# A change to a kernel

A Trainium2 kernel in Tile for eight cores. Each change is traced through the code before it is run; then its result is given, and at the end why.

## The inputs

From the reference program:

~~~python
D_MODEL = 1024
BATCH = 1
SEQ = 128
DEPTH = 4
DEC_BATCH = 1
DEC_SEQ = 512
PAST_LEN = 128
GRID_W = 64
N_MIXERS = 3
N_HEADS = 16
N_KV_HEADS = 4
HEAD_DIM = D_MODEL // N_HEADS
Q_PER_KV = N_HEADS // N_KV_HEADS
QKV_DIM = (N_HEADS + 2 * N_KV_HEADS) * HEAD_DIM
WINDOW = 128
BLOCK = 128
ROPE_THETA = 10000.0
POOL_WINDOWS = (2, 4, 8, 16)
N_POOL_GROUPS = 4
POOL_GROUP_DIM = D_MODEL // N_POOL_GROUPS
N_FFT_GROUPS = 4
FFT_GROUP_DIM = D_MODEL // N_FFT_GROUPS
D_FF = ((8 * D_MODEL // 3 + 127) // 128) * 128
CONV_W = 3
EPS = 1e-6
NEG_INF = -1e30
N_ATTN_LAYERS = (DEPTH + 2) // 3
N_POOL_LAYERS = (DEPTH + 1) // 3
N_FFT_LAYERS = DEPTH // 3
kernel_name = 'hybrid_diffusion_prefix_trunk_step'
_drawn_inputs = setup_float32
def setup_float32(seed: int = 0) -> dict:
    key = jax.random.key(0)
    ks = jax.random.split(key, 24)
    def nrm(k, shape, scale=1.0):
        return jax.random.normal(k, shape, jnp.float32) * scale
    cache_shape = (DEC_BATCH, N_ATTN_LAYERS, PAST_LEN, N_KV_HEADS, HEAD_DIM)
    return {
        'x_prompt': nrm(ks[0], (BATCH, SEQ, D_MODEL)),
        'x_sample': nrm(ks[1], (DEC_BATCH, DEC_SEQ, D_MODEL)),
        'cache_k': nrm(ks[2], cache_shape),
        'cache_v': nrm(ks[3], cache_shape),
        'c': nrm(ks[4], (DEC_BATCH, D_MODEL)),
        'c_ctx': nrm(ks[5], (D_MODEL,)),
        'norm_mix': 1.0 + nrm(ks[6], (DEPTH, D_MODEL), 0.1),
        'norm_ffn': 1.0 + nrm(ks[7], (DEPTH, D_MODEL), 0.1),
        'ada_w': nrm(ks[8], (DEPTH, D_MODEL, 6 * D_MODEL), 0.5 * D_MODEL ** -0.5),
        'ada_b': nrm(ks[9], (DEPTH, 6 * D_MODEL), 0.02),
        'attn_w_qkv': nrm(ks[10], (N_ATTN_LAYERS, D_MODEL, QKV_DIM), D_MODEL ** -0.5),
        'attn_q_norm': 1.0 + nrm(ks[11], (N_ATTN_LAYERS, HEAD_DIM), 0.1),
        'attn_k_norm': 1.0 + nrm(ks[12], (N_ATTN_LAYERS, HEAD_DIM), 0.1),
        'attn_sink': nrm(ks[13], (N_ATTN_LAYERS, N_HEADS)),
        'attn_w_o': nrm(ks[14], (N_ATTN_LAYERS, N_HEADS * HEAD_DIM, D_MODEL), (N_HEADS * HEAD_DIM) ** -0.5),
        'pool_w': nrm(ks[15], (N_POOL_LAYERS, N_POOL_GROUPS, POOL_GROUP_DIM, POOL_GROUP_DIM), POOL_GROUP_DIM ** -0.5),
        'pool_scale': 1.0 + nrm(ks[16], (N_POOL_LAYERS, D_MODEL), 0.1),
        'fnet_w': nrm(ks[17], (N_FFT_LAYERS, D_MODEL, D_MODEL), D_MODEL ** -0.5),
        'ffn_w_in': nrm(ks[18], (DEPTH, D_MODEL, 2 * D_FF), D_MODEL ** -0.5),
        'ffn_conv_w': nrm(ks[19], (DEPTH, CONV_W, 2 * D_FF), CONV_W ** -0.5),
        'ffn_conv_b': nrm(ks[20], (DEPTH, 2 * D_FF), 0.02),
        'ffn_w_out': nrm(ks[21], (DEPTH, D_FF, D_MODEL), D_FF ** -0.5),
    }
def setup_float32(seed=0):
    import zlib
    import numpy as np
    out = dict(_drawn_inputs(seed))
    spreads = {}
    factors = {'cache_k': 3.174, 'attn_q_norm': 8.0, 'attn_sink': 8.0, 'ffn_conv_b': 5.079}
    for name, (base, spread) in spreads.items():
        noise = np.random.default_rng([zlib.crc32(name.encode()), seed]).standard_normal(out[name].shape)
        drawn = base * np.exp(spread * noise) if base else spread * noise
        out[name] = __import__('jax').numpy.asarray(drawn.astype(out[name].dtype))
    for name, factor in factors.items():
        out[name] = (out[name] * factor).astype(out[name].dtype)
    return out
def setup_inputs():
    return {k: jnp.asarray(v).astype(jnp.bfloat16) for k, v in setup_float32(0).items()}
~~~

## The kernel

This version passes the check below.

~~~python
import math
import numpy as np
import ml_dtypes
from concourse import mybir, bass
M8 = ("core_a", "core_b", "hbm")
ALU = mybir.AluOpType
ACT = mybir.ActivationFunctionType
AX = mybir.AxisListType
BF = mybir.dt.bfloat16
F32 = mybir.dt.float32
I32 = mybir.dt.int32
EPS = 1e-6
P = 128
CH = [(256, 0), (256, 0), (128, 1)]
KIND = [0, 1, 2, 0]
def input_shard_spec():
    return {
        "x_prompt": (None, None, M8),
        "x_sample": (None, None, M8),
        "norm_mix": (None, M8),
        "norm_ffn": (None, M8),
        "ada_w": (None, None, M8),
        "ada_b": (None, M8),
        "attn_w_o": (None, None, M8),
        "pool_w": (None, ("core_a", "core_b"), None, "hbm"),
        "pool_scale": (None, M8),
        "fnet_w": (None, None, M8),
        "ffn_w_out": (None, M8, None),
    }
def _bf(a):
    return np.ascontiguousarray(np.asarray(a, np.float32).astype(ml_dtypes.bfloat16))
def _tables():
    t = {}
    i = np.arange(128)
    masks = np.zeros((128, 2, 128), np.float32)
    masks[:, 0, :] = np.where(i[None, :] >= i[:, None], 0.0, -1e30)
    masks[:, 1, :] = np.where(i[None, :] <= i[:, None], 0.0, -1e30)
    t["masks"] = _bf(masks)
    half = 32
    inv = 1.0 / (10000.0 ** (np.arange(0, half, 2, dtype=np.float32) / half))
    tok = np.arange(512)
    ar = (tok // 64).astype(np.float32)[:, None] * inv
    ac = (tok % 64).astype(np.float32)[:, None] * inv
    cos = np.concatenate([np.cos(ar), np.cos(ar), np.cos(ac), np.cos(ac)], 1)
    sin = np.concatenate([-np.sin(ar), np.sin(ar), -np.sin(ac), np.sin(ac)], 1)
    rope = np.tile(np.stack([cos, sin], 0).reshape(2, 4, 128, 1, 64), (1, 1, 1, 3, 1))
    t["rope"] = _bf(rope.transpose(2, 0, 1, 3, 4).reshape(128, 2, 768))
    def pool(L, win):
        lo = win // 2
        hi = win - lo - 1
        m = np.zeros((L, L), np.float64)
        for o in range(L):
            s, e = max(o - lo, 0), min(o + hi + 1, L)
            m[s:e, o] = 1.0 / (e - s)
            m[o, o] -= 1.0
        return m
    pm = []
    for core in range(8):
        win = (2, 4, 8, 16)[core // 2]
        a = pool(512, win).reshape(4, 128, 512).transpose(1, 0, 2).reshape(128, 2048)
        pm.append(np.concatenate([a, pool(128, win)], 1))
    t["pm"] = _bf(np.concatenate(pm, 0))
    oh = np.zeros((8, 128, 8), np.float32)
    for core in range(8):
        for k in range(8):
            oh[core, :, k] = 1.0 if k // 2 == core // 2 else 0.0
    t["onehot"] = oh.reshape(1024, 8)
    def dft(L, s):
        a = 2 * np.pi * ((np.arange(L)[:, None] * np.arange(L)[None, :]) % L) / L
        return np.cos(a) * s, np.sin(a) * s
    c, s = dft(512, 1 / math.sqrt(512 * 256))
    a = np.stack([c, -s], 1).reshape(4, 128, 2, 512).transpose(1, 0, 2, 3).reshape(128, -1)
    c, s = dft(128, 1 / math.sqrt(128 * 256))
    b = np.stack([c, -s], 1).reshape(128, -1)
    t["dftL"] = _bf(np.concatenate([a, b], 1))
    c, s = dft(256, 1.0)
    t["dftD"] = _bf(np.stack([c, s], 1).reshape(2, 128, 2, 256).transpose(1, 0, 2, 3).reshape(128, -1))
    t["ident"] = _bf(np.eye(128))
    t["identf"] = np.eye(128, dtype=np.float32)
    return t
def kernel(tc, ins, outs):
    nc = tc.nc
    V, S, G, T, SP = nc.vector, nc.scalar, nc.gpsimd, nc.tensor, nc.sync
    groups = [list(range(8))]
    tabs = {k: nc.inline_tensor(v, name="tab_" + k) for k, v in _tables().items()}
    pid = SP.partition_id()
    pidv = V.partition_id()
    import contextlib
    st = contextlib.ExitStack()
    with st:
        cp = st.enter_context(tc.sbuf_pool(name="const", bufs=1))
        wp = st.enter_context(tc.sbuf_pool(name="wts", bufs=2))
        kp = st.enter_context(tc.sbuf_pool(name="work", bufs=2))
        sp = st.enter_context(tc.sbuf_pool(name="small", bufs=2))
        pp = st.enter_context(tc.psum_pool(name="psum", bufs=1))
        def ps(shape, dt, tag, bufs):
            return pp.tile(shape, dt, name="ps_" + tag, tag=tag, bufs=bufs)
        def after(inst, mark):
            if mark is not None:
                tc.add_manual_dep(inst.ins, mark.ins.name, mybir.DependencyInfo(mybir.DependencyClass.Sync, mybir.DependencyReason.DATA), reason="pace loads")
        def load(out, in_, mark=None):
            after(SP.dma_start(out=out, in_=in_), mark)
        ident = cp.tile([P, P], BF, name="ident")
        S.dma_start(out=ident[:], in_=tabs["ident"][:, :])
        rows = cp.tile([64, P], BF, name="rows")
        V.memset(rows[:], 0.0)
        S.dma_start(out=rows[0:8, :], in_=ins["c"].rearrange("b (k p) -> (b k) p", p=P))
        S.dma_start(out=rows[8:16, :], in_=ins["c_ctx"].rearrange("(k p) -> k p", p=P))
        S.dma_start(out=rows[16:40, :], in_=ins["ada_b"].rearrange("l (t p) -> (l t) p", p=P))
        S.dma_start(out=rows[40:44, :], in_=ins["norm_mix"][:, :])
        S.dma_start(out=rows[44:48, :], in_=ins["norm_ffn"][:, :])
        S.dma_start(out=rows[48:49, :], in_=ins["pool_scale"][:, :])
        adaw = {}
        def load_ada(l, mark=None):
            t = wp.tile([P, 8, 768], BF, name="adaw", tag="adaw", bufs=1)
            src = ins["ada_w"][l].rearrange("(k p) c -> p k c", p=P)
            for h in range(2):
                load(t[:, 4 * h:4 * h + 4], src[:, 4 * h:4 * h + 4], mark)
            adaw[l] = t
        load_ada(0)
        xin = cp.tile([P, 5, P], BF, name="xin")
        load(xin[:, 0:4, :], ins["x_sample"][0].rearrange("(t p) c -> p t c", p=P))
        load(xin[:, 4, :], ins["x_prompt"][0])
        wqkv = {}
        wo = {}
        def load_qkv(j, mark=None):
            t = cp.tile([P, 8, 256], BF, name=f"wqkv{j}")
            src = ins["attn_w_qkv"][j].rearrange("(k p) c -> p k c", p=P)
            load(t[:, :, 0:128], src[:, :, bass.ds(pid * 128, 128)], mark)
            load(t[:, :, 128:192], src[:, :, bass.ds((pid // 2) * 64 + 1024, 64)], mark)
            load(t[:, :, 192:256], src[:, :, bass.ds((pid // 2) * 64 + 1280, 64)], mark)
            wqkv[j] = t
        def load_wo(j, mark=None):
            t = cp.tile([P, 8, P], BF, name=f"wo{j}")
            load(t[:], ins["attn_w_o"][j].rearrange("(k p) c -> p k c", p=P), mark)
            wo[j] = t
        load_qkv(0)
        masks = cp.tile([P, 2, P], BF, name="masks")
        rope = kp.tile([P, 2, 768], BF, name="rope", tag="us", bufs=1)
        identf = cp.tile([P, P], F32, name="identf")
        sink = cp.tile([P, 2, 16], BF, name="sink")
        gqk = cp.tile([P, 2, 2, 64], BF, name="gqk")
        ckin = cp.tile([P, 2, 2, 64], BF, name="ckin")
        cv = cp.tile([P, 2, 64], BF, name="cv")
        cw = cp.tile([32, 384], BF, name="cw")
        V.memset(cw[:], 0.0)
        def load_small(mark):
            load(gqk[:, :, 0, :], ins["attn_q_norm"].rearrange("j d -> (j d)").partition_broadcast(P).rearrange("p (j d) -> p j d", j=2), mark)
            load(gqk[:, :, 1, :], ins["attn_k_norm"].rearrange("j d -> (j d)").partition_broadcast(P).rearrange("p (j d) -> p j d", j=2), mark)
            load(rope[:], tabs["rope"][:, :, :], mark)
            load(sink[:], ins["attn_sink"].rearrange("j h -> (j h)").partition_broadcast(P).rearrange("p (j h) -> p j h", j=2), mark)
            load(masks[:], tabs["masks"][:, :, :], mark)
            for j in range(2):
                load(ckin[:, j, 0, :].unsqueeze(1), ins["cache_k"][0, j][:, bass.ds(pid // 2, 1), :], mark)
                load(cv[:, j, :].unsqueeze(1), ins["cache_v"][0, j][:, bass.ds(pid // 2, 1), :], mark)
            load(identf[:], tabs["identf"][:, :], mark)
        def load_conv(mark):
            for h in range(2):
                load(cw[12 * h:12 * h + 12, 0:352], ins["ffn_conv_w"].rearrange("l t c -> (l t) c")[:, bass.ds(pid * 352 + 2816 * h, 352)], mark)
                load(cw[24 + 4 * h:28 + 4 * h, 0:352], ins["ffn_conv_b"][:, bass.ds(pid * 352 + 2816 * h, 352)], mark)
        win, wout = {}, {}
        def load_ffn(l, mark=None):
            a = wp.tile([P, 8, 2, 384], BF, name="win", tag="win")
            G.memset(a[:, :, :, 352:384], 0.0)
            src = ins["ffn_w_in"][l].rearrange("(k p) c -> p k c", p=P)
            for h in range(2):
                load(a[:, :, h, 0:352], src[:, :, bass.ds(pid * 352 + 2816 * h, 352)], mark)
            b = wp.tile([P, 3, 1024], BF, name="wout", tag="wout")
            load(b[:, 0:2, :], ins["ffn_w_out"][l][0:256].rearrange("(k p) c -> p k c", p=P), mark)
            load(b[0:96, 2, :], ins["ffn_w_out"][l][256:352], mark)
            win[l] = a
            wout[l] = b
        pw = cp.tile([P, 2, P], BF, name="pw")
        onehot = cp.tile([P, 8], F32, name="onehot")
        pm = cp.tile([P, 2048 + 128], BF, name="pm")
        Wp = cp.tile([P, 8, P], BF, name="Wp")
        def load_pool(mark):
            load(pw[:], ins["pool_w"][0, 0].rearrange("(k p) c -> p k c", p=P), mark)
            load(onehot[:], tabs["onehot"][bass.ds(pid * 128, 128), :], mark)
            load(pm[:], tabs["pm"][bass.ds(pid * 128, 128), :], mark)
            for k in range(8):
                G.tensor_scalar(out=Wp[:, k, :], in0=pw[:, k % 2, :], scalar1=onehot[:, k:k + 1], scalar2=None, op0=ALU.mult)
        fw = cp.tile([P, 8, P], BF, name="fw")
        dftD = cp.tile([P, 2, 2, 256], BF, name="dftD")
        dftL = cp.tile([P, 4096 + 256], BF, name="dftL")
        def load_fft(mark):
            load(fw[:], ins["fnet_w"][0].rearrange("(k p) c -> p k c", p=P), mark)
            load(dftD[:].rearrange("p a b c -> p (a b c)"), tabs["dftD"][:, :], mark)
            load(dftL[:, 0:2048], tabs["dftL"][:, 0:2048], mark)
            load(dftL[:, 2048:], tabs["dftL"][:, 2048:], mark)
        ones = cp.tile([P, 1], BF, name="ones")
        V.memset(ones[:], 1.0)
        onesb = cp.tile([P, P], BF, name="onesb")
        V.memset(onesb[:], 1.0)
        NT = [n // P for n, _ in CH]
        WID = [n + 2 * (n // P) for n, _ in CH]
        Hb = [[cp.tile([P, 8, WID[c] // 2], F32, name=f"H{g}_{c}") for c in range(3)] for g in range(2)]
        Ob = [cp.tile([P, 8, CH[c][0]], BF, name=f"O{c}") for c in range(3)]
        Zb = [cp.tile([P, 8, CH[c][0]], BF, name=f"Z{c}") for c in range(3)]
        Mb = cp.tile([P, 4, 8, 12], F32, name="Mb")
        KV = [cp.tile([P, 8, 128], BF, name=f"KV{j}") for j in range(2)]
        nsem = 4 + 3 * 8 + 3 * 2 + 3 * 4 + 2 + 5
        shared = [b[:] for g in Hb for b in g] + [b[:] for b in Ob + Zb + KV] + [Mb[:]]
        cc = st.enter_context(tc.collective(replica_groups=groups, shared_outs=shared, sems=nsem))
        sem_i = [0]
        def bcast(dst, src, **kw):
            s = cc.sems[sem_i[0]]
            sem_i[0] += 1
            inc = cc.remote_dma_broadcast_einops(dst, src, remote_sem=s, **kw)
            cc.wait_inc(s, inc, acquire=[dst])
            return cc.last_trigger
        pt = ps([P, 64], BF, "tp", 1)
        T.transpose(pt[:], rows[:], ident[0:64, 0:64])
        cols = cp.tile([P, 64], F32, name="cols")
        V.tensor_copy(cols[:], pt[:])
        csil = cp.tile([P, 8, 2], BF, name="csil")
        S.activation(out=csil[:].rearrange("p k c -> p c k"), in_=cols[:, 0:16].rearrange("p (c k) -> p c k", c=2), func=ACT.Silu)
        adab = cols[:, 16:40].rearrange("p (l t) -> p l t", l=4)
        xc = [cp.tile([P, n], F32, name=f"x{c}") for c, (n, _) in enumerate(CH)]
        for c in range(3):
            for i in range(NT[c]):
                t = 2 * c + i
                pt = ps([P, P], BF, "tp", 1)
                T.transpose(pt[:], xin[:, t, :], ident[:])
                V.tensor_copy(xc[c][:, i * P:(i + 1) * P], pt[:])
        own = {}
        def ada(l):
            pa = ps([P, 6, 2], F32, "tp", 1)
            for t in range(6):
                for k in range(8):
                    T.matmul(pa[:, t, :], lhsT=adaw[l][:, k, t * P:(t + 1) * P], rhs=csil[:, k, :], start=(k == 0), stop=(k == 7))
            ms = sp.tile([P, 6, 2], F32, name="ms", tag="ms")
            V.tensor_tensor(out=ms[:], in0=pa[:], in1=adab[:, l, :].unsqueeze(2).broadcast_to([P, 6, 2]), op=ALU.add)
            trig = bcast(Mb[:, l], ms[:].rearrange("p t c -> p (t c)"), repeat="R p f -> S p R f")
            mv = Mb[:, l].rearrange("p r (t c) -> p (r t) c", c=2).rearrange("p (m j) c -> p m j c", m=6)
            o = cp.tile([P, 6, 2], F32, name=f"own{l}")
            V.tensor_copy(o[:].unsqueeze(2), mv[:, :, bass.ds(pidv, 1), :])
            gs = cp.tile([P, 2, 2], F32, name=f"gs{l}")
            for w in range(2):
                V.scalar_tensor_tensor(out=gs[:, w, :], in0=o[:, 3 * w + 1, :], scalar=1.0, in1=cols[:, 40 + 4 * w + l:41 + 4 * w + l].broadcast_to([P, 2]), op0=ALU.add, op1=ALU.mult)
            sh = cp.tile([P, 2, 8, 2], BF, name=f"sh{l}")
            V.tensor_copy(sh[:], mv[:, 0::3, :, :])
            own[l] = (o, gs, sh)
            return trig
        first = ada(0)
        load_small(first)
        gq8 = cp.tile([P, 2, 192], BF, name="gq8")
        cg = cp.tile([P, 2, 4, 192], BF, name="cg")
        sg_ = cp.tile([P, 2, 4, 192], BF, name="sg_")
        def prep_rope(j):
            g3 = gq8[:, j, :].rearrange("p (h d) -> p h d", h=3)
            V.tensor_copy(g3[:, 0:2, :], gqk[:, j, 0, :].unsqueeze(1).broadcast_to([P, 2, 64]))
            V.tensor_scalar(out=g3[:, 2, :], in0=gqk[:, j, 1, :], scalar1=8.0, scalar2=None, op0=ALU.mult)
            g4 = gq8[:, j, :].rearrange("p (g s e) -> p g s e", s=2, e=16)
            gw = sp.tile([P, 192], BF, name="gw", tag="gw")
            w4 = gw[:].rearrange("p (g s e) -> p g s e", s=2, e=16)
            for s_ in range(2):
                V.tensor_copy(w4[:, :, s_, :], g4[:, :, 1 - s_, :])
            V.tensor_tensor(out=cg[:, j], in0=rope[:, 0].rearrange("p (t f) -> p t f", t=4), in1=gq8[:, j, :].unsqueeze(1).broadcast_to([P, 4, 192]), op=ALU.mult)
            V.tensor_tensor(out=sg_[:, j], in0=rope[:, 1].rearrange("p (t f) -> p t f", t=4), in1=gw[:].unsqueeze(1).broadcast_to([P, 4, 192]), op=ALU.mult)
        prep_rope(0)
        sinks = cp.tile([P, 2, 2], F32, name="sinks")
        nsink = cp.tile([P, 2, 2], F32, name="nsink")
        ckT = cp.tile([P, 2, P], BF, name="ckT")
        def prep_attn():
            V.tensor_copy(sinks[:].unsqueeze(2), sink[:].rearrange("p j (k t) -> p j k t", t=2)[:, :, bass.ds(pidv, 1), :])
            V.tensor_scalar(out=nsink[:], in0=sinks[:], scalar1=-1.0, scalar2=None, op0=ALU.mult)
            for j in range(2):
                G.tensor_copy(ckin[:, j, 1, :], ckin[:, j, 0, :])
                pt = ps([P, P], BF, "tp", 1)
                T.transpose(pt[:], ckin[:, j].rearrange("p a d -> p (a d)"), ident[:])
                V.tensor_copy(ckT[:, j, :], pt[:])
        convc = cp.tile([P, 3, 32], F32, name="convc")
        convs = cp.tile([P, 3, 8], F32, name="convs")
        def prep_conv():
            for t in range(3):
                pt = ps([P, 32], BF, "tp", 1)
                T.transpose(pt[:], cw[:, t * P:(t + 1) * P], ident[0:32, 0:32])
                V.tensor_copy(convc[:, t, :], pt[:])
            V.tensor_reduce(out=convs[:], in_=convc[:, :, 0:24].rearrange("p t (g k) -> p t g k", k=3), axis=AX.X, op=ALU.add)
        ffc = {}
        def prep_ffn(l):
            sh = own[l][2]
            pw_ = ps([P, 6, 2], F32, "tp", 1)
            for mt in range(3):
                for h in range(2):
                    for k in range(8):
                        T.matmul(pw_[:, 2 * mt + h, :], lhsT=win[l][:, k, h, mt * P:(mt + 1) * P], rhs=sh[:, 1, k, :], start=(k == 0), stop=(k == 7))
            pad = kp.tile([P, 6, 2], BF, name="pad", tag="pad")
            V.tensor_scalar(out=pad[:], in0=pw_[:], scalar1=-1.0, scalar2=None, op0=ALU.mult)
            cb = kp.tile([P, 6, 2], F32, name="cb", tag="cb")
            cvv = convs[:].rearrange("p t (h l) -> p t h l", h=2)[:, :, :, l].unsqueeze(3).broadcast_to([P, 3, 2, 2])
            cbb = convc[:, :, 24:32].rearrange("p t (h l) -> p t h l", h=2)[:, :, :, l].unsqueeze(3).broadcast_to([P, 3, 2, 2])
            c4 = cb[:].rearrange("p (t h) c -> p t h c", h=2)
            V.tensor_tensor(out=c4, in0=pw_[:].rearrange("p (t h) c -> p t h c", h=2), in1=cvv, op=ALU.mult)
            V.tensor_tensor(out=c4, in0=c4, in1=cbb, op=ALU.add)
            dg = kp.tile([P, 6, 3, P], BF, name="dg", tag="dg", bufs=1)
            for mt in range(3):
                for h in range(2):
                    for i in range(3):
                        q = 12 * h + 3 * l + i
                        V.tensor_scalar(out=dg[:, 2 * mt + h, i, :], in0=ident[:], scalar1=convc[:, mt, q:q + 1], scalar2=None, op0=ALU.mult)
            ffc[l] = (pad, cb, dg)
        bias = {}
        def prep_bias(l, j):
            sh = own[l][2]
            for cd in range(2):
                pb = ps([P, 256], F32, "sc", 2)
                for k in range(8):
                    T.matmul(pb[:], lhsT=sh[:, 0, k, cd:cd + 1].broadcast_to([P, P]), rhs=wqkv[j][:, k, :], start=(k == 0), stop=(k == 7))
                b = kp.tile([P, 256], F32, name="qb", tag=f"rb{cd}", bufs=1)
                V.tensor_copy(b[:], pb[:])
                bias[j, cd] = b
        def rsqrt(out, v, w):
            it = sp.tile([P, w], I32, name="rs_i", tag=f"rs_i{w}")
            V.tensor_scalar(out=it[:], in0=v.bitcast(I32), scalar1=1, scalar2=None, op0=ALU.arith_shift_right)
            y = sp.tile([P, w], F32, name="rs_y", tag=f"rs_y{w}")
            V.tensor_scalar(out=y[:].bitcast(I32), in0=it[:], scalar1=-1.0, scalar2=float(0x5F3759DF), op0=ALU.mult, op1=ALU.add)
            t = sp.tile([P, w], F32, name="rs_t", tag=f"rs_t{w}")
            for i in range(3):
                V.tensor_tensor(out=t[:], in0=y[:], in1=y[:], op=ALU.mult)
                V.scalar_tensor_tensor(out=t[:], in0=t[:], scalar=-0.5, in1=v, op0=ALU.mult, op1=ALU.mult)
                V.scalar_tensor_tensor(out=(out if i == 2 else y[:]), in0=t[:], scalar=1.5, in1=y[:], op0=ALU.add, op1=ALU.mult)
        gen = [0, 0, 0]
        cur = [None, None, None]
        mark = [None]
        def send(l, w, c):
            gs = own[l][1]
            n, cd = CH[c]
            g = gen[c]
            gen[c] ^= 1
            hf = kp.tile([P, WID[c] // 2], F32, name=f"hs{c}", tag=f"hs{c}")
            hs = hf[:].bitcast(BF)
            sq = kp.tile([P, n], BF, name=f"sq{c}", tag=f"sq{c}")
            S.activation(out=sq[:], in_=xc[c][:], func=ACT.Square)
            pq = ps([P, 2], F32, "tp", 1)
            for i in range(NT[c]):
                T.matmul(pq[:, i:i + 1], lhsT=sq[:, i * P:(i + 1) * P], rhs=ones[:], start=True, stop=True)
            V.tensor_scalar(out=hs[:, 0:n], in0=xc[c][:], scalar1=gs[:, w, cd:cd + 1], scalar2=None, op0=ALU.mult)
            V.tensor_copy(hf[:, n // 2:], pq[:, 0:NT[c]])
            mark[0] = bcast(Hb[g][c][:], hf[:], repeat="R p f -> S p R f")
            cur[c] = Hb[g][c]
        def recv(c):
            n = CH[c][0]
            Hf = cur[c]
            v = sp.tile([P, NT[c]], F32, name="ssv", tag=f"ssv{c}")
            V.tensor_reduce(out=v[:], in_=Hf[:, :, n // 2:].rearrange("p r t -> p t r"), axis=AX.X, op=ALU.add)
            V.tensor_scalar(out=v[:], in0=v[:], scalar1=1.0 / 1024, scalar2=EPS, op0=ALU.mult, op1=ALU.add)
            r = sp.tile([P, NT[c]], F32, name="rr", tag=f"rr{c}")
            rsqrt(r[:], v[:], NT[c])
            return Hf[:].bitcast(BF), r
        def add_x(c, psum, gain):
            V.scalar_tensor_tensor(out=xc[c][:], in0=psum, scalar=gain, in1=xc[c][:], op0=ALU.mult, op1=ALU.add)
        qkT, vt, ys = {}, {}, {}
        def attn_qkv(j, chunks):
            kvs = None
            for c in chunks:
                n, cd = CH[c]
                H, r = recv(c)
                nt = NT[c]
                qf = kp.tile([P, nt, 256], BF, name="qf", tag=f"qf{nt}", bufs=2)
                for i in range(nt):
                    pq = ps([P, 256], F32, "mm", 4)
                    for k in range(8):
                        T.matmul(pq[:], lhsT=H[:, k, i * P:(i + 1) * P], rhs=wqkv[j][:, k, :], start=(k == 0), stop=(k == 7))
                    V.scalar_tensor_tensor(out=qf[:, i, :], in0=pq[:], scalar=r[:, i:i + 1], in1=bias[j, cd][:], op0=ALU.mult, op1=ALU.add)
                sq = kp.tile([P, nt, 192], F32, name="qsq", tag=("zs0" if nt == 2 else "zs2"), bufs=1)
                S.activation(out=sq[:], in_=qf[:, :, 0:192], func=ACT.Square)
                v = sp.tile([P, nt * 3], F32, name="qv", tag=f"qv{nt}")
                V.tensor_reduce(out=v[:].rearrange("p (t h) -> p t h", t=nt), in_=sq[:].rearrange("p t (h d) -> p t h d", h=3), axis=AX.X, op=ALU.add)
                V.tensor_scalar(out=v[:], in0=v[:], scalar1=64 * EPS, scalar2=None, op0=ALU.add)
                ri = kp.tile([P, nt, 3], F32, name="qr", tag=f"qr{c}")
                rsqrt(ri[:].rearrange("p t h -> p (t h)"), v[:], nt * 3)
                yn = kp.tile([P, nt, 2], F32, name="yn", tag=f"yn{c}")
                V.tensor_scalar(out=yn[:], in0=ri[:, :, 0:2], scalar1=-1.0, scalar2=None, op0=ALU.mult)
                qk = kp.tile([P, nt, 256], BF, name="qk", tag=f"qk{nt}", bufs=1)
                t1 = kp.tile([P, nt, 192], BF, name="rt1", tag="rt1", bufs=2)
                if cd == 1:
                    V.tensor_tensor(out=t1[:, 0, :], in0=qf[:, 0, 0:192], in1=gq8[:, j, :], op=ALU.mult)
                else:
                    t2 = kp.tile([P, nt, 192], BF, name="rt2", tag="zs1", bufs=1)
                    V.tensor_tensor(out=t1[:], in0=qf[:, :, 0:192], in1=cg[:, j, 2 * c:2 * c + nt, :], op=ALU.mult)
                    for s_ in range(2):
                        for i in range(nt):
                            q4 = qf[:, i, 0:192].rearrange("p (g s e) -> p g s e", s=2, e=16)
                            o4 = t2[:, i].rearrange("p (g s e) -> p g s e", s=2, e=16)
                            sn = sg_[:, j, 2 * c + i, :].rearrange("p (g s e) -> p g s e", s=2, e=16)
                            V.tensor_tensor(out=o4[:, :, s_, :], in0=q4[:, :, 1 - s_, :], in1=sn[:, :, s_, :], op=ALU.mult)
                    V.tensor_tensor(out=t1[:], in0=t1[:], in1=t2[:], op=ALU.add)
                S.copy(qk[:, :, 0:128], t1[:, :, 0:128])
                for i in range(nt):
                    V.tensor_scalar(out=qk[:, i, 128:256].rearrange("p (a d) -> p a d", a=2), in0=t1[:, i, 128:192].unsqueeze(1).broadcast_to([P, 2, 64]), scalar1=ri[:, i, 2:3], scalar2=None, op0=ALU.mult)
                if cd == 1:
                    kvs = kp.tile([P, 128], BF, name="kvs", tag="kvs")
                    G.tensor_copy(kvs[:, 0:64], qk[:, 0, 128:192])
                    G.tensor_copy(kvs[:, 64:128], qf[:, 0, 192:256])
                for i in range(nt):
                    pt = ps([P, 256], BF, "mm", 4)
                    T.transpose(pt[:, 0:128], qk[:, i, 0:128], ident[:])
                    T.transpose(pt[:, 128:256], qk[:, i, 128:256], ident[:])
                    t = kp.tile([P, 256], BF, name="qkT", tag=f"qkT{2 * c + i}", bufs=1)
                    V.tensor_copy(t[:], pt[:])
                    qkT[2 * c + i] = t
                    vt[2 * c + i] = qf[:, i, 192:256]
                    ys[2 * c + i] = (ri[:, i, 0:2], yn[:, i, :])
            return kvs
        def attn_core(j, chunks):
            for c in chunks:
                n, cd = CH[c]
                os_ = kp.tile([P, n], BF, name="os", tag=f"os{c}")
                for i in range(NT[c]):
                    t = 2 * c + i
                    if cd == 1:
                        keys = [(qkT[t][:, 128:256], vt[t], None)]
                    else:
                        keys = []
                        for d in (-1, 0, 1):
                            if 0 <= t + d < 4:
                                keys.append((qkT[t + d][:, 128:256], vt[t + d], None if d == 0 else (d + 1) // 2))
                        keys.append((ckT[:, j, :], cv[:, j, :], None))
                    nk = len(keys)
                    mx = sp.tile([P, 2], F32, name="mx", tag="mx")
                    scs = []
                    for h in range(2):
                        hs = slice(64 * h, 64 * h + 64)
                        sc = ps([P, nk * P], F32, "sc", 2)
                        for a, (kt, _, mk) in enumerate(keys):
                            T.matmul(sc[:, a * P:(a + 1) * P], lhsT=qkT[t][hs, 0:128], rhs=kt[hs, :], start=True, stop=(mk is None))
                            if mk is not None:
                                T.matmul(sc[:, a * P:(a + 1) * P], lhsT=ident[:], rhs=masks[:, mk, :], start=False, stop=True)
                        V.tensor_reduce(out=mx[:, h:h + 1], in_=sc[:], axis=AX.X, op=ALU.max)
                        scs.append(sc)
                    y, yneg = ys[t]
                    nm = sp.tile([P, 2], F32, name="nm", tag="nm")
                    V.tensor_tensor(out=nm[:], in0=mx[:], in1=yneg, op=ALU.mult)
                    V.tensor_tensor(out=nm[:], in0=nm[:], in1=nsink[:, j, :], op=ALU.min)
                    es = sp.tile([P, 2], F32, name="es", tag="es")
                    V.tensor_tensor(out=es[:], in0=sinks[:, j, :], in1=nm[:], op=ALU.add)
                    den = sp.tile([P, 2], F32, name="den", tag="den")
                    prs = []
                    for h in range(2):
                        pr = kp.tile([P, 512], BF, name="pr", tag="pr", bufs=4)
                        S.activation(out=pr[:, 0:nk * P], in_=scs[h][:], func=ACT.Exp, bias=nm[:, h:h + 1], scale=y[:, h:h + 1], accum_out=den[:, h:h + 1])
                        prs.append(pr)
                    S.activation(out=es[:], in_=es[:], func=ACT.Exp)
                    V.tensor_tensor(out=den[:], in0=den[:], in1=es[:], op=ALU.add)
                    V.reciprocal(den[:], den[:])
                    on = kp.tile([P, P], BF, name="on", tag="on")
                    po = ps([P, P], F32, "mm", 4)
                    for h in range(2):
                        pr = prs[h]
                        pt = ps([P, 512], BF, "mm", 4)
                        for a in range(nk):
                            T.transpose(pt[:, a * P:(a + 1) * P], pr[:, a * P:(a + 1) * P], ident[:])
                        pT = kp.tile([P, 512], BF, name="pT", tag="pT", bufs=3)
                        (V.tensor_copy if h == 0 else S.copy)(pT[:, 0:nk * P], pt[:, 0:nk * P])
                        for a, (_, vv, _m) in enumerate(keys):
                            T.matmul(po[:, 64 * h:64 * h + 64], lhsT=pT[:, a * P:(a + 1) * P], rhs=vv, start=(a == 0), stop=(a == nk - 1))
                    V.tensor_tensor(out=on[:].rearrange("p (h d) -> p h d", h=2), in0=po[:].rearrange("p (h d) -> p h d", h=2), in1=den[:].unsqueeze(2).broadcast_to([P, 2, 64]), op=ALU.mult)
                    pt = ps([P, P], BF, "tp", 1)
                    T.transpose(pt[:], on[:], ident[:])
                    V.tensor_copy(os_[:, i * P:(i + 1) * P], pt[:])
                bcast(Ob[c][:], os_[:], repeat="R p f -> S p R f")
        def put_kv(j, kvs):
            bcast(KV[j][:], kvs[:], repeat="R p f -> S p R f")
            for i_out, off in ((2, 0), (3, 64)):
                SP.dma_start(out=outs[i_out][0, j], in_=KV[j][:].rearrange("p (g b) f -> p g b f", b=2)[:, :, 0, off:off + 64])
        def attn_out(l, j, c):
                n, cd = CH[c]
                pm_ = ps([P, n], F32, "mm", 4)
                for k in range(8):
                    T.matmul(pm_[:], lhsT=wo[j][:, k, :], rhs=Ob[c][:, k, :], start=(k == 0), stop=(k == 7))
                add_x(c, pm_[:], own[l][0][:, 2, cd:cd + 1])
        def poolmix(l, chunks):
            o6 = own[l][0]
            ys = {}
            for c in chunks:
                n, cd = CH[c]
                H, r = recv(c)
                for i in range(NT[c]):
                    py = ps([P, P], F32, "mm", 4)
                    for k in range(8):
                        T.matmul(py[:], lhsT=H[:, k, i * P:(i + 1) * P], rhs=Wp[:, k, :], start=(k == 0), stop=(k == 7))
                    y = kp.tile([P, 256], BF, name="y", tag=f"y{2 * c + i}", bufs=1)
                    S.activation(out=y[:, 0:P], in_=py[:], func=ACT.Copy, scale=r[:, i:i + 1])
                    ys[2 * c + i] = y
            gp = sp.tile([P, 2], F32, name="gp", tag="gp")
            V.tensor_scalar(out=gp[:], in0=o6[:, 2, :], scalar1=cols[:, 48:49], scalar2=None, op0=ALU.mult)
            for c in chunks:
                n, cd = CH[c]
                po = ps([P, n], F32, "mm", 4)
                if cd == 1:
                    T.matmul(po[:], lhsT=ys[4][:, 0:P], rhs=pm[:, 2048:2176], start=True, stop=True)
                else:
                    tin = (0, 1, 2) if c == 0 else (1, 2, 3)
                    for a, t in enumerate(tin):
                        T.matmul(po[:], lhsT=ys[t][:, 0:P], rhs=pm[:, 512 * t + 256 * c:512 * t + 256 * c + 256], start=(a == 0), stop=(a == 2))
                add_x(c, po[:], gp[:, cd:cd + 1])
                send(l, 1, c)
        Wcs = cp.tile([P, 8, 256], BF, name="Wcs")
        def prep_fft():
            fv = fw[:].rearrange("p (g j) c -> p g j c", j=2)
            wv = Wcs[:].rearrange("p (g t) c -> p g t c", t=2)
            for ct in range(2):
                for s_ in range(2):
                    pf = ps([P, 4, P], F32, "sc", 2)
                    for jt in range(2):
                        T.matmul(pf[:], lhsT=dftD[:, jt, s_, ct * P:(ct + 1) * P], rhs=fv[:, :, jt, :], start=(jt == 0), stop=(jt == 1))
                    V.tensor_copy(wv[:, :, ct, s_ * P:(s_ + 1) * P], pf[:])
        fsv = cp.tile([P, 2], F32, name="fsv")
        def prep_fsv(l):
            pv = ps([P, 2], F32, "tp", 1)
            for k in range(8):
                T.matmul(pv[:], lhsT=Wcs[:, k, 0:P], rhs=own[l][2][:, 0, k, :], start=(k == 0), stop=(k == 7))
            for cd, L in ((0, 512), (1, 128)):
                V.tensor_scalar(out=fsv[:, cd:cd + 1], in0=pv[:, cd:cd + 1], scalar1=math.sqrt(L / 256), scalar2=None, op0=ALU.mult)
        def fftmix(l, chunks):
            o6 = own[l][0]
            ys = {}
            for c in chunks:
                n, cd = CH[c]
                H, r = recv(c)
                for i in range(NT[c]):
                    py = ps([P, 256], F32, "mm", 4)
                    for k in range(8):
                        T.matmul(py[:], lhsT=H[:, k, i * P:(i + 1) * P], rhs=Wcs[:, k, :], start=(k == 0), stop=(k == 7))
                    y = kp.tile([P, 256], BF, name="y", tag=f"y{2 * c + i}", bufs=1)
                    S.activation(out=y[:], in_=py[:], func=ACT.Copy, scale=r[:, i:i + 1])
                    ys[2 * c + i] = y
            for c in chunks:
                n, cd = CH[c]
                if c != 1:
                    V.scalar_tensor_tensor(out=xc[c][:, 0:1], in0=fsv[:, cd:cd + 1], scalar=o6[:, 2, cd:cd + 1], in1=xc[c][:, 0:1], op0=ALU.mult, op1=ALU.add)
                po = ps([P, n], F32, "mm", 4)
                if cd == 1:
                    for s_ in range(2):
                        T.matmul(po[:], lhsT=ys[4][:, s_ * P:(s_ + 1) * P], rhs=dftL[:, 4096 + 128 * s_:4224 + 128 * s_], start=(s_ == 0), stop=(s_ == 1))
                else:
                    for t in range(4):
                        for s_ in range(2):
                            off = (t * 2 + s_) * 512 + 256 * c
                            T.matmul(po[:], lhsT=ys[t][:, s_ * P:(s_ + 1) * P], rhs=dftL[:, off:off + 256], start=(t == 0 and s_ == 0), stop=(t == 3 and s_ == 1))
                add_x(c, po[:], o6[:, 2, cd:cd + 1])
                send(l, 1, c)
        def ffn(l, mid=None, mixp=None, filler=None):
            o6 = own[l][0]
            wi, wo_ = win[l], wout[l]
            pad, cb, dg = ffc[l]
            us = [kp.tile([P, 6, 514], BF, name="us", tag="us", bufs=1), kp.tile([P, 6, 130], BF, name="up", tag="up", bufs=1)]
            for cd in range(2):
                V.tensor_copy(us[cd][:, :, 0::us[cd].shape[2] - 1], pad[:, :, cd:cd + 1].broadcast_to([P, 6, 2]))
            acts = [kp.tile([P, 3, CH[c][0]], BF, name="act", tag=f"act{c}", bufs=1) for c in range(3)]
            first_mm = []
            def up(c):
                n, cd = CH[c]
                H, r = recv(c)
                rh = sp.tile([P, 2, NT[c]], BF, name="rh", tag=f"rh{c}")
                V.tensor_copy(rh[:, 0, :], r[:])
                V.tensor_tensor(out=rh[:, 1, :], in0=r[:], in1=rh[:, 0, :], op=ALU.subtract)
                rf = sp.tile([P, 2, NT[c]], F32, name="rf", tag=f"rf{c}")
                V.tensor_copy(rf[:], rh[:])
                D = kp.tile([P, 2, NT[c], P], BF, name="rD", tag=f"zs{c}", bufs=1)
                for e in range(2):
                    for i in range(NT[c]):
                        V.tensor_scalar(out=D[:, e, i, :], in0=ident[:], scalar1=rf[:, e, i:i + 1], scalar2=None, op0=ALU.mult)
                rb = kp.tile([P, n], F32, name="rb", tag=f"rb{c}", bufs=1)
                base = 1 + (256 if c == 1 else 0)
                pus = []
                def evac(m):
                    V.tensor_tensor(out=us[cd][:, m, base:base + n], in0=pus[m][:], in1=rb[:], op=ALU.mult)
                for m in range(6):
                    mt, h = m // 2, m % 2
                    pu = ps([P, n], F32, "mm", 4)
                    pus.append(pu)
                    for k in range(8):
                        first_mm.append(T.matmul(pu[:], lhsT=wi[:, k, h, mt * P:(mt + 1) * P], rhs=H[:, k, 0:n], start=(k == 0), stop=(k == 7)))
                    if m == 1:
                        pr = ps([P, n], F32, "sc", 2)
                        for e in range(2):
                            T.matmul(pr[:], lhsT=onesb[:], rhs=D[:, e].rearrange("p t q -> p (t q)"), start=(e == 0), stop=(e == 1))
                        S.copy(rb[:], pr[:])
                        evac(0)
                        evac(1)
                    if m > 1:
                        evac(m)
            def conv(c):
                n, cd = CH[c]
                base = 1 + (256 if c == 1 else 0)
                u = us[cd]
                for mt in range(3):
                    pcs = []
                    for h in range(2):
                        m = 2 * mt + h
                        pc = ps([P, n], F32, "sc", 2)
                        for i in range(3):
                            T.matmul(pc[:], lhsT=dg[:, m, i, :], rhs=u[:, m, base - 1 + i:base - 1 + i + n], start=(i == 0), stop=(i == 2))
                        pcs.append(pc)
                    sg = kp.tile([P, 256], BF, name="sg", tag="sg", bufs=2)
                    S.activation(out=sg[:, 0:n], in_=pcs[0][:], func=ACT.Silu, bias=cb[:, 2 * mt, cd:cd + 1])
                    V.scalar_tensor_tensor(out=acts[c][:, mt, :], in0=pcs[1][:], scalar=cb[:, 2 * mt + 1, cd:cd + 1], in1=sg[:, 0:n], op0=ALU.add, op1=ALU.mult)
            def down(c):
                n, cd = CH[c]
                zs = kp.tile([P, 8, n], BF, name="zs", tag=f"zs{c}", bufs=1)
                for mo in range(8):
                    pd = ps([P, n], F32, "mm", 4)
                    for kk in range(3):
                        kpn = P if kk < 2 else 96
                        T.matmul(pd[:], lhsT=wo_[0:kpn, kk, mo * P:(mo + 1) * P], rhs=acts[c][0:kpn, kk, :], start=(kk == 0), stop=(kk == 2))
                    (S.copy if mo % 2 else V.tensor_copy)(zs[:, mo, :], pd[:])
                bcast(Zb[c][:], zs[:], rearrange="R p S f -> S p R f")
            def zsum(c):
                n, cd = CH[c]
                pz = ps([P, n], F32, "mm", 4)
                for k in range(8):
                    T.matmul(pz[:], lhsT=ident[:], rhs=Zb[c][:, k, :], start=(k == 0), stop=(k == 7))
                add_x(c, pz[:], o6[:, 5, cd:cd + 1])
            def nxt(c):
                zsum(c)
                if l < 3:
                    send(l + 1, 0, c)
                else:
                    store(c)
            up(0)
            if mid:
                mid(first_mm[0])
            if mixp:
                mixp()
            up(1)
            if l == 3:
                up(2)
            conv(0)
            down(0)
            if l == 3:
                conv(2)
            conv(1)
            down(1)
            if l == 3:
                down(2)
            nxt(0)
            if l < 3:
                up(2)
            nxt(1)
            if l < 3:
                conv(2)
                down(2)
            if filler:
                filler()
            return lambda: nxt(2)
        def store(c):
            cd = CH[c][1]
            for i in range(NT[c]):
                t = 2 * c + i
                pt = ps([P, P], F32, "sc", 2)
                T.transpose(pt[:], xc[c][:, i * P:(i + 1) * P], identf[:])
                ft = kp.tile([P, P], BF, name="ft", tag="ft")
                V.tensor_copy(ft[:], pt[:])
                F = Ob[c][:].rearrange("p a b -> p (a b)")[:, i * 1024:(i + 1) * 1024]
                bcast(F.rearrange("p (r f) -> p r f", r=8), ft[:], repeat="R p f -> S p R f")
                dst = outs[1][0, t * P:(t + 1) * P, :] if cd == 0 else outs[0][0]
                SP.dma_start(out=dst, in_=F)
        for c in range(3):
            send(0, 0, c)
        load_wo(0, mark[0])
        load_conv(mark[0])
        load_ffn(0, mark[0])
        load_ada(1, mark[0])
        prep_attn()
        prep_bias(0, 0)
        kvs = attn_qkv(0, (0, 1, 2))
        load_pool(mark[0])
        prep_rope(1)
        prep_conv()
        prep_ffn(0)
        attn_core(0, (0, 1, 2))
        put_kv(0, kvs)
        for c in range(3):
            attn_out(0, 0, c)
            send(0, 1, c)
        def mid0(m):
            load_ffn(1, m)
            ada(1)
            load_ada(2, m)
            load_fft(m)
        zp = ffn(0, mid0, None, lambda: prep_ffn(1))
        poolmix(1, (0, 1))
        zp()
        def mid1(m):
            load_ffn(2, m)
            ada(2)
            load_ada(3, m)
            load_qkv(1, m)
            load_wo(1, m)
        def fill1():
            prep_fft()
            prep_fsv(2)
            prep_ffn(2)
        zp = ffn(1, mid1, lambda: poolmix(1, (2,)), fill1)
        fftmix(2, (0, 1))
        zp()
        def mid2(m):
            load_ffn(3, m)
            ada(3)
        def fill2():
            prep_bias(3, 1)
            prep_ffn(3)
        zp = ffn(2, mid2, lambda: fftmix(2, (2,)), fill2)
        attn_qkv(1, (0, 1))
        zp()
        attn_core(1, (0, 1))
        kvs = attn_qkv(1, (2,))
        attn_core(1, (2,))
        put_kv(1, kvs)
        for c in range(3):
            attn_out(3, 1, c)
            send(3, 1, c)
        ffn(3)()
~~~

## The check

Each version is built for the chip and then run in the instruction-level simulator with its race detector on. The run must end, and the outputs must be finite and agree with the reference within bounds. A version can fail by a data race, a semaphore race, a deadlock, NaN or inf, wrong values, a read of memory that it has not written, or a refusal by the build. The simulator fills memory that was never written with NaN and refuses most reads of bytes that still belong to an earlier tile. Tile gives a tile its slot at its first write; tiles of one tag take their slots in the order in which the code first writes them, while other ready work may be reordered; a deadlock over slots is found when the kernel is built.

## Change 1, to the kernel above

~~~diff
--- before.py
+++ after.py
@@ -159,9 +159,11 @@
                 load(cw[12 * h:12 * h + 12, 0:352], ins["ffn_conv_w"].rearrange("l t c -> (l t) c")[:, bass.ds(pid * 352 + 2816 * h, 352)], mark)
                 load(cw[24 + 4 * h:28 + 4 * h, 0:352], ins["ffn_conv_b"][:, bass.ds(pid * 352 + 2816 * h, 352)], mark)
         win, wout = {}, {}
+        winb = [cp.tile([P, 8, 2, 384], BF, name=f"win{i}") for i in range(2)]
+        for a in winb:
+            G.memset(a[:, :, :, 352:384], 0.0)
         def load_ffn(l, mark=None):
-            a = wp.tile([P, 8, 2, 384], BF, name="win", tag="win")
-            G.memset(a[:, :, :, 352:384], 0.0)
+            a = winb[l % 2]
             src = ins["ffn_w_in"][l].rearrange("(k p) c -> p k c", p=P)
             for h in range(2):
                 load(a[:, :, h, 0:352], src[:, :, bass.ds(pid * 352 + 2816 * h, 352)], mark)
@@ -189,7 +191,7 @@
             load(dftL[:, 0:2048], tabs["dftL"][:, 0:2048], mark)
             load(dftL[:, 2048:], tabs["dftL"][:, 2048:], mark)
         ones = cp.tile([P, 1], BF, name="ones")
-        V.memset(ones[:], 1.0)
+        V.memset(ones[:], 1.0 / 1024)
         onesb = cp.tile([P, P], BF, name="onesb")
         V.memset(onesb[:], 1.0)
         NT = [n // P for n, _ in CH]
@@ -311,16 +313,8 @@
                 b = kp.tile([P, 256], F32, name="qb", tag=f"rb{cd}", bufs=1)
                 V.tensor_copy(b[:], pb[:])
                 bias[j, cd] = b
-        def rsqrt(out, v, w):
-            it = sp.tile([P, w], I32, name="rs_i", tag=f"rs_i{w}")
-            V.tensor_scalar(out=it[:], in0=v.bitcast(I32), scalar1=1, scalar2=None, op0=ALU.arith_shift_right)
-            y = sp.tile([P, w], F32, name="rs_y", tag=f"rs_y{w}")
-            V.tensor_scalar(out=y[:].bitcast(I32), in0=it[:], scalar1=-1.0, scalar2=float(0x5F3759DF), op0=ALU.mult, op1=ALU.add)
-            t = sp.tile([P, w], F32, name="rs_t", tag=f"rs_t{w}")
-            for i in range(3):
-                V.tensor_tensor(out=t[:], in0=y[:], in1=y[:], op=ALU.mult)
-                V.scalar_tensor_tensor(out=t[:], in0=t[:], scalar=-0.5, in1=v, op0=ALU.mult, op1=ALU.mult)
-                V.scalar_tensor_tensor(out=(out if i == 2 else y[:]), in0=t[:], scalar=1.5, in1=y[:], op0=ALU.add, op1=ALU.mult)
+        def rsqrt(out, v, eps):
+            G.tensor_scalar(out=out, in0=v, scalar1=eps, scalar2=-0.5, op0=ALU.add, op1=ALU.pow)
         gen = [0, 0, 0]
         cur = [None, None, None]
         mark = [None]
@@ -345,18 +339,18 @@
             Hf = cur[c]
             v = sp.tile([P, NT[c]], F32, name="ssv", tag=f"ssv{c}")
             V.tensor_reduce(out=v[:], in_=Hf[:, :, n // 2:].rearrange("p r t -> p t r"), axis=AX.X, op=ALU.add)
-            V.tensor_scalar(out=v[:], in0=v[:], scalar1=1.0 / 1024, scalar2=EPS, op0=ALU.mult, op1=ALU.add)
             r = sp.tile([P, NT[c]], F32, name="rr", tag=f"rr{c}")
-            rsqrt(r[:], v[:], NT[c])
+            rsqrt(r[:], v[:], EPS)
             return Hf[:].bitcast(BF), r
         def add_x(c, psum, gain):
             V.scalar_tensor_tensor(out=xc[c][:], in0=psum, scalar=gain, in1=xc[c][:], op0=ALU.mult, op1=ALU.add)
         qkT, vt, ys = {}, {}, {}
         def attn_qkv(j, chunks):
             kvs = None
+            hr = {c: recv(c) for c in chunks}
             for c in chunks:
                 n, cd = CH[c]
-                H, r = recv(c)
+                H, r = hr[c]
                 nt = NT[c]
                 qf = kp.tile([P, nt, 256], BF, name="qf", tag=f"qf{nt}", bufs=2)
                 for i in range(nt):
@@ -368,9 +362,8 @@
                 S.activation(out=sq[:], in_=qf[:, :, 0:192], func=ACT.Square)
                 v = sp.tile([P, nt * 3], F32, name="qv", tag=f"qv{nt}")
                 V.tensor_reduce(out=v[:].rearrange("p (t h) -> p t h", t=nt), in_=sq[:].rearrange("p t (h d) -> p t h d", h=3), axis=AX.X, op=ALU.add)
-                V.tensor_scalar(out=v[:], in0=v[:], scalar1=64 * EPS, scalar2=None, op0=ALU.add)
                 ri = kp.tile([P, nt, 3], F32, name="qr", tag=f"qr{c}")
-                rsqrt(ri[:].rearrange("p t h -> p (t h)"), v[:], nt * 3)
+                rsqrt(ri[:].rearrange("p t h -> p (t h)"), v[:], 64 * EPS)
                 yn = kp.tile([P, nt, 2], F32, name="yn", tag=f"yn{c}")
                 V.tensor_scalar(out=yn[:], in0=ri[:, :, 0:2], scalar1=-1.0, scalar2=None, op0=ALU.mult)
                 qk = kp.tile([P, nt, 256], BF, name="qk", tag=f"qk{nt}", bufs=1)
@@ -474,9 +467,10 @@
         def poolmix(l, chunks):
             o6 = own[l][0]
             ys = {}
+            hr = {c: recv(c) for c in chunks}
             for c in chunks:
                 n, cd = CH[c]
-                H, r = recv(c)
+                H, r = hr[c]
                 for i in range(NT[c]):
                     py = ps([P, P], F32, "mm", 4)
                     for k in range(8):
@@ -517,9 +511,10 @@
         def fftmix(l, chunks):
             o6 = own[l][0]
             ys = {}
+            hr = {c: recv(c) for c in chunks}
             for c in chunks:
                 n, cd = CH[c]
-                H, r = recv(c)
+                H, r = hr[c]
                 for i in range(NT[c]):
                     py = ps([P, 256], F32, "mm", 4)
                     for k in range(8):
@@ -551,18 +546,21 @@
                 V.tensor_copy(us[cd][:, :, 0::us[cd].shape[2] - 1], pad[:, :, cd:cd + 1].broadcast_to([P, 6, 2]))
             acts = [kp.tile([P, 3, CH[c][0]], BF, name="act", tag=f"act{c}", bufs=1) for c in range(3)]
             first_mm = []
+            hD = {}
+            def scale_diag(c):
+                H, r = recv(c)
+                rh = sp.tile([P, NT[c]], BF, name="rh", tag=f"rh{c}")
+                V.tensor_copy(rh[:], r[:])
+                rl = sp.tile([P, NT[c]], F32, name="rl", tag=f"rl{c}")
+                V.tensor_tensor(out=rl[:], in0=r[:], in1=rh[:], op=ALU.subtract)
+                D = kp.tile([P, 2, NT[c], P], BF, name="rD", tag=f"zs{c}", bufs=1)
+                for e, sc in enumerate((r, rl)):
+                    for i in range(NT[c]):
+                        V.tensor_scalar(out=D[:, e, i, :], in0=ident[:], scalar1=sc[:, i:i + 1], scalar2=None, op0=ALU.mult)
+                hD[c] = (H, D)
             def up(c):
                 n, cd = CH[c]
-                H, r = recv(c)
-                rh = sp.tile([P, 2, NT[c]], BF, name="rh", tag=f"rh{c}")
-                V.tensor_copy(rh[:, 0, :], r[:])
-                V.tensor_tensor(out=rh[:, 1, :], in0=r[:], in1=rh[:, 0, :], op=ALU.subtract)
-                rf = sp.tile([P, 2, NT[c]], F32, name="rf", tag=f"rf{c}")
-                V.tensor_copy(rf[:], rh[:])
-                D = kp.tile([P, 2, NT[c], P], BF, name="rD", tag=f"zs{c}", bufs=1)
-                for e in range(2):
-                    for i in range(NT[c]):
-                        V.tensor_scalar(out=D[:, e, i, :], in0=ident[:], scalar1=rf[:, e, i:i + 1], scalar2=None, op0=ALU.mult)
+                H, D = hD[c]
                 rb = kp.tile([P, n], F32, name="rb", tag=f"rb{c}", bufs=1)
                 base = 1 + (256 if c == 1 else 0)
                 pus = []
@@ -620,6 +618,8 @@
                     send(l + 1, 0, c)
                 else:
                     store(c)
+            scale_diag(0)
+            scale_diag(1)
             up(0)
             if mid:
                 mid(first_mm[0])
@@ -627,6 +627,7 @@
                 mixp()
             up(1)
             if l == 3:
+                scale_diag(2)
                 up(2)
             conv(0)
             down(0)
@@ -638,6 +639,7 @@
                 down(2)
             nxt(0)
             if l < 3:
+                scale_diag(2)
                 up(2)
             nxt(1)
             if l < 3:
@@ -681,8 +683,9 @@
             ada(1)
             load_ada(2, m)
             load_fft(m)
-        zp = ffn(0, mid0, None, lambda: prep_ffn(1))
+        zp = ffn(0, mid0)
         poolmix(1, (0, 1))
+        prep_ffn(1)
         zp()
         def mid1(m):
             load_ffn(2, m)
@@ -693,23 +696,21 @@
         def fill1():
             prep_fft()
             prep_fsv(2)
-            prep_ffn(2)
         zp = ffn(1, mid1, lambda: poolmix(1, (2,)), fill1)
         fftmix(2, (0, 1))
+        prep_ffn(2)
         zp()
         def mid2(m):
             load_ffn(3, m)
             ada(3)
-        def fill2():
-            prep_bias(3, 1)
-            prep_ffn(3)
-        zp = ffn(2, mid2, lambda: fftmix(2, (2,)), fill2)
+        zp = ffn(2, mid2, lambda: fftmix(2, (2,)), lambda: prep_bias(3, 1))
         attn_qkv(1, (0, 1))
         zp()
         attn_core(1, (0, 1))
         kvs = attn_qkv(1, (2,))
         attn_core(1, (2,))
         put_kv(1, kvs)
+        prep_ffn(3)
         for c in range(3):
             attn_out(3, 1, c)
             send(3, 1, c)
~~~

### Trace

1. The hunks, in order.
 - (a) `win` moves from pool `wts` (tag `win`, bufs=2) to two const tiles `winb[0..1]`, memset once on columns 352:384.
 - (b) `ones` becomes 1/1024.
 - (c) `rsqrt` becomes one GpSimd `tensor_scalar` with add then pow, taking `eps` instead of a width. Tags `rs_i*`, `rs_y*`, `rs_t*` go.
 - (d) `recv` and `attn_qkv` drop their affine steps on V.
 - (e) `attn_qkv`, `poolmix` and `fftmix` call `recv` for all chunks first, into `hr` (tags `ssv{c}`, `rr{c}`).
 - (f) `scale_diag` is split out of `up`. `rh` shrinks, `rl{c}` is new, `rf` goes, and D in tag `zs{c}` is written earlier.
 - (g) `prep_ffn(1)`, `prep_ffn(2)` and `prep_ffn(3)` move later (tags `tp`, `pad`, `cb`, `dg`).

2. Hunk (a), bytes. One `win` tile is 8*2*384*2 = 12288 bytes per partition. Two slots become two const tiles, so the total stays the same. The removed Newton tags outweigh the new `rl` tags.
 Who writes columns 352:384 for layers 2 and 3? `load_ffn` writes only `a[:, :, h, 0:352]`, so the zeros from `G.memset(a[:, :, :, 352:384], 0.0)` persist. For mt=2 the matmul reads columns 256:384: 96 loaded and 32 zero. All are written.

3. Hunk (a), reuse.
 - `load_ffn(2)` writes `winb[0]` in `mid1`, inside `ffn(1)`. The readers of layer 0 weights are `prep_ffn(0)` and `up(0..2)` of `ffn(0)`. All are traced before `ffn(0)` returns, because `up(2)` precedes `return lambda: nxt(2)`. They are accesses to the same tile, so Tile orders the DMA after them.
 - `load_ffn(3)` writes `winb[1]` in `mid2`, after `ffn(1)` and after the moved `prep_ffn(1)`.
 - Could a moved `prep_ffn` read a replaced buffer? `prep_ffn(1)` reads `win[1]`, loaded in `mid0`, and `winb[1]` is next written in `mid2`. `prep_ffn(2)` reads `winb[0]` after `mid1`, and no later load targets it. `prep_ffn(3)` reads `winb[1]` after `mid2`. Each reads its own layer's weights.

4. Hunk (b). 1/1024 is a power of two, so bf16 holds it exactly. `ones` is read only in `send`, as rhs of the `pq` matmul. Each core's part becomes sum/1024, and the reduction over r in `recv` gives the mean square. The dropped `scalar1=1.0 / 1024` is thereby replaced, and EPS is added in `rsqrt`. `onesb` is a different tile and stays 1.0, so the broadcast of D in `up` keeps its scale.

5. Hunk (c), operands. `G.tensor_scalar(out=out, in0=v, scalar1=eps, scalar2=-0.5, op0=ALU.add, op1=ALU.pow)` has an fp32 SBUF input, an fp32 SBUF output and two immediates. The Trainium skill's GPSIMD page bars PSUM operands from this engine; `v` and `r` come from pools `sp` and `kp`, both SBUF. The passing code already issues a GpSimd `tensor_scalar` with mult; whether pow is accepted there the Trainium skill does not say. No printed line shows a refusal, so this stays a residual risk.
 Shapes: in `recv` both are [P,NT]. In `attn_qkv`, `v` is [P,nt*3] and `ri` rearranges to [P,nt*3], contiguous.
 Is the base positive? It is a sum of squares plus eps, so the power is finite. For q and k, (sum+64*EPS)^-0.5 is what the Newton loop approximated, so the factor 8 in `gq8` still fits.

6. Hunk (c), order. V reduces into `v`, G writes `r`, and V, ScalarE or GpSimd reads follow through Tile's tracking. Both callers pass slices of pool tiles, so the cross-engine dependencies are seen. Does a G op read what another Q7 core wrote on G just before? `v` is written by V, and the op stays within each partition, so the same-engine hazard does not arise. V's two-port lock against GpSimd only delays.

7. Hunk (e). Does any early `recv` take the wrong generation?
 - `attn_qkv(0,(0,1,2))` follows three sends.
 - `poolmix(1,(0,1))` follows `nxt(0)` and `nxt(1)` of `ffn(0)`; its own `send(l, 1, c)` comes in the second loop, after all of `hr`.
 - `poolmix(1,(2,))` runs in `ffn(1)` after `zp()` has sent chunk 2.
 - `fftmix` has the same form.
 - `attn_qkv(1,(0,1))` follows `nxt(0)` and `nxt(1)` of `ffn(2)`, and chunk 2 follows `zp()`.
 `H` is captured per chunk. The tags `ssv{c}` and `rr{c}` have two slots and one tile per chunk in each call, so no slot waits on a later reader.

8. Hunk (f), generations. `scale_diag(0)` and `scale_diag(1)` need the mixer sends of chunks 0 and 1.
 - l=0: three sends precede `ffn(0)`.
 - l=1: `poolmix(1,(0,1))` sent both.
 - l=2: `fftmix(2,(0,1))` sent both.
 - l=3: the loop sends all three.
 For chunk 2 at l=1, `mixp()` sends it and `scale_diag(2)` comes after `nxt(0)`, so `cur[2]` is the mixer output. At l=3 it follows `up(1)`, with the chunk already sent. `nxt(0)` changes `cur[0]` only, after `up(0)` is done. `hD[1]` is used before `nxt(1)`.

9. Hunk (f), slots. Could single-slot `zs1` deadlock while D waits for `up(1)`? Between `scale_diag(1)` and `up(1)` come `up(0)`, `mid` and `mixp`. These use `rb0`, `mm`, `sc`, `tp`, `y4`, `sq2`, `hs2`, loads and ada tiles, and no `zs` tag. The next `zs1` tile is `down(1)`, after `up(1)`. `zs0` D is read in `up(0)`, before `down(0)`. `zs2` D is read in `up(2)`, before `down(2)`, in both branches. Earlier `zs` tiles (`qsq`, `rt2`, previous `down`) have all their readers traced before. No cycle forms.

10. Hunk (f), values. The first diagonal is ident*r rounded to the bf16 tile D, the value `rh` holds. The second is ident*(r-rh) rounded to bf16, where the old code rounded the same difference into `rh[:, 1]`. The sum in `up` is the same two-term split. Scalars `r` and `rl` are fp32 [P,1] SBUF columns, and `rl` is written just before use.

11. Hunk (g). `dg` has one slot. `prep_ffn(1)` allocates it after `ffn(0)`, whose last reader is `conv(2)`, traced before return. `prep_ffn(2)` follows `ffn(1)` and `prep_ffn(3)` follows `ffn(2)`. Each `ffc[l]` exists before `pad, cb, dg = ffc[l]`. `own[2]` and `own[3]` come from `mid1` and `mid2`. `prep_bias(3,1)` still comes after the last `up` of `ffn(2)`, so its `rb0`/`rb1` tiles are not requested too soon, and `ffn(3)` takes those slots after `attn_qkv` has read the biases. `tp` is one PSUM slot used start to finish in each helper.

12. Semaphores and remote writes. None of the moved blocks calls `bcast`, so the order of `cc.sems` indices is unchanged on every core. Could a remote send overwrite `Hb[g][c]` while a neighbour still reads it? A send two generations later needs the neighbour's intermediate send. That send depends on the neighbour's H matmuls and, through r or D, on its reduction of H. Moving `rsqrt` to G keeps that chain: `v`, `r`, D, `rb`, `us`, `acts`, Z, x. The overwrite is ordered.

13. Weighing. No step found a fault. The riskiest new access is the early D in `zs1`, closed by `up(1)` preceding `down(1)` with no other `zs1` tile between. Next is the reuse of `winb`, closed by every `up` being traced before `ffn` returns. The remaining doubt is whether the builder takes pow on GpSimd. The forecast is that the version passes.

Verdict before the run: it passes the check (chance of passing: 88 in 100).

### Result

The version was refused by the build.

~~~text
AssertionError: tensor_scalar on nc.gpsimd: op0=add and op1=pow must each be one of bypass, add, subtract, mult, max, min, is_equal, is_gt, is_ge, is_le, is_lt, the Pool engine's TENSOR_SCALAR op set (neuron-cc: NCC_IXCG966 "Instruction engine check failed (Pool)"; a bit-vector op pair is a Vector-engine-only form there, NCC_IBIR766). not_equal and the bit-vector ops run on nc.vector.tensor_scalar; divide, pow, mod and abs_max on neither engine's tensor_scalar
~~~

## Trying a fix

Step 5 only left this open as a doubt. The message refuses a `tensor_scalar` on `nc.gpsimd` with `op0=add` and `op1=pow`: add is in the listed set, pow is not, and pow is allowed on neither engine's `tensor_scalar`. Change 1 set this off with the one line in `rsqrt`, reached from both `recv` and `attn_qkv`; no other printed line uses pow. A repair has to supply (v + eps)^-0.5 from permitted operations for both callers. Moving the line to V would not help. The integer shift that seeds the Newton loop belongs on V, while the eps addition and the three Newton rounds need only mult and add and can stay on GpSimd. The mean scaling in `ones` and the eps argument remain; each call supplies its width again.

~~~diff
--- before.py
+++ after.py
@@ -314,6 +314,16 @@
                 V.tensor_copy(b[:], pb[:])
                 bias[j, cd] = b
-        def rsqrt(out, v, eps):
-            G.tensor_scalar(out=out, in0=v, scalar1=eps, scalar2=-0.5, op0=ALU.add, op1=ALU.pow)
+        def rsqrt(out, v, eps, w):
+            G.tensor_scalar(out=v, in0=v, scalar1=eps, scalar2=None, op0=ALU.add)
+            it = sp.tile([P, w], I32, name="rs_i", tag=f"rs_i{w}")
+            V.tensor_scalar(out=it[:], in0=v.bitcast(I32), scalar1=1, scalar2=None, op0=ALU.arith_shift_right)
+            y = sp.tile([P, w], F32, name="rs_y", tag=f"rs_y{w}")
+            V.tensor_scalar(out=y[:].bitcast(I32), in0=it[:], scalar1=-1.0, scalar2=float(0x5F3759DF), op0=ALU.mult, op1=ALU.add)
+            t = sp.tile([P, w], F32, name="rs_t", tag=f"rs_t{w}")
+            for i in range(3):
+                G.tensor_tensor(out=t[:], in0=y[:], in1=y[:], op=ALU.mult)
+                G.tensor_tensor(out=t[:], in0=t[:], in1=v, op=ALU.mult)
+                G.tensor_scalar(out=t[:], in0=t[:], scalar1=-0.5, scalar2=1.5, op0=ALU.mult, op1=ALU.add)
+                G.tensor_tensor(out=(out if i == 2 else y[:]), in0=t[:], in1=y[:], op=ALU.mult)
         gen = [0, 0, 0]
         cur = [None, None, None]
@@ -341,5 +351,5 @@
             V.tensor_reduce(out=v[:], in_=Hf[:, :, n // 2:].rearrange("p r t -> p t r"), axis=AX.X, op=ALU.add)
             r = sp.tile([P, NT[c]], F32, name="rr", tag=f"rr{c}")
-            rsqrt(r[:], v[:], EPS)
+            rsqrt(r[:], v[:], EPS, NT[c])
             return Hf[:].bitcast(BF), r
         def add_x(c, psum, gain):
@@ -364,5 +374,5 @@
                 V.tensor_reduce(out=v[:].rearrange("p (t h) -> p t h", t=nt), in_=sq[:].rearrange("p t (h d) -> p t h d", h=3), axis=AX.X, op=ALU.add)
                 ri = kp.tile([P, nt, 3], F32, name="qr", tag=f"qr{c}")
-                rsqrt(ri[:].rearrange("p t h -> p (t h)"), v[:], 64 * EPS)
+                rsqrt(ri[:].rearrange("p t h -> p (t h)"), v[:], 64 * EPS, nt * 3)
                 yn = kp.tile([P, nt, 2], F32, name="yn", tag=f"yn{c}")
                 V.tensor_scalar(out=yn[:], in0=ri[:, :, 0:2], scalar1=-1.0, scalar2=None, op0=ALU.mult)
~~~

GpSimd now receives only add and mult, both in the printed list, and V performs the same seed operations as the passing kernel, so the refusal should go. The values follow the same three Newton rounds. The temporary tags return with their old widths and two slots, and the removed `rf` tags offset `rl`. Remaining risks are a refusal of the in-place GpSimd forms and a fault in the moved blocks that the build error hid; both look small. Chance of passing: 88 in 100.

The patched version passed the check.

The run confirms that the build accepts add and mult in GpSimd's `tensor_scalar` and the in-place `tensor_tensor` forms, and that the rest of change 1 passes with them; the patched version was not run on a chip. The patch cures the fault. It gives up the single-instruction `rsqrt`: the seed is back on V, and three Newton rounds run on GpSimd. No hunk was tested alone.

## Why change 1 failed

What decides is the op set of the instruction form on its engine: both ops of a `tensor_scalar` must be in that set. The message refuses the op pair itself and names no shape, dtype or memory of an operand. The rule comes from the build's own check of the Pool engine. Before the change, `rsqrt` formed the power from a shift, multiplications and additions on V, and the only `G.tensor_scalar` used mult.

On a chip. The build refuses this version, so no program exists and nothing reaches a chip.

The trace in hindsight. Step 5 went wrong in its weighing. It quoted the failing line, checked memory, dtype, shape and sign, and left the acceptance of pow as "a residual risk". The precedent it named, `G.tensor_scalar` with `op0=ALU.mult` in `load_pool`, vouches only for mult. The printed code gave a reason to rank the doubt higher: no `ALU.pow` stands anywhere in the passing kernel, which spends three Newton rounds on `rsqrt`. The op was therefore new there, and step 13 still named `zs1` as the riskiest access.

Step 9's list between `scale_diag(1)` and `up(1)` leaves out `us`, `gp` and the tags of `recv` in `mixp`; none is a `zs` tag, so its conclusion stands. Step 6 counts GpSimd among the readers of the `rsqrt` result; only V and ScalarE read it there, which changes nothing in its conclusion. The patched version, which keeps the buffers and orderings that steps 2, 3, 7 to 9 and 11 examine, passed.

To carry over. When a change moves arithmetic to another engine or brings in an ALU op the kernel has not used, check that op against that engine's set for that very instruction form. An accepted `mult` in `G.tensor_scalar` says nothing of `pow`.
